# A change to a kernel

A Trainium2 kernel in Tile for eight cores. Each change is traced through the code before it is run; then its result is given, and at the end why.

## The inputs

From the reference program:

~~~python
D_MODEL = 1024
BATCH = 1
SEQ = 512
DEPTH = 1
CTX_LEN = 256
GRID_W = 64
H_A = 8
DK_A = 128
DV_A = 128
W_A = H_A * DV_A
QKV_A = 2 * H_A * DK_A + W_A
CONV_W = 5
H_B = 4
DQK_B = 128
DV_B = 256
W_B = H_B * DV_B
CHUNK = 64
EPS = 1e-6
COL_NAMES = ('a_q', 'a_k', 'a_v', 'a_z', 'a_beta', 'a_alpha',
             'b_q', 'b_k', 'b_v', 'b_o', 'b_z', 'b_i', 'b_f',
             'g_a', 'g_b')
COL_SIZES = (H_A * DK_A, H_A * DK_A, W_A, W_A, 2 * H_A, 2 * H_A,
             H_B * DQK_B, H_B * DQK_B, W_B, W_B, W_B, 2 * H_B, 2 * H_B,
             D_MODEL, D_MODEL)
COL_OFFSETS = tuple(int(o) for o in np.cumsum(COL_SIZES)[:-1])
N_COLS = int(sum(COL_SIZES))
kernel_name = 'hybrid_deltanet_mlstm_prefix_dit'
_drawn_inputs = setup_float32
def setup_float32(seed: int = 0) -> dict:
    key = jax.random.key(0)
    ks = jax.random.split(key, 20)
    f32 = jnp.float32
    def nrm(k, shape, s):
        return jax.random.normal(k, shape, f32) * s
    x = nrm(ks[0], (BATCH, SEQ, D_MODEL), 1.0)
    c = nrm(ks[1], (BATCH, D_MODEL), 1.0)
    ctx = nrm(ks[2], (BATCH, CTX_LEN, D_MODEL), 1.0)
    c_ctx = nrm(ks[3], (D_MODEL,), 1.0)
    ada_w = nrm(ks[4], (DEPTH, D_MODEL, 3 * D_MODEL), 0.5 * D_MODEL ** -0.5)
    ada_b = nrm(ks[5], (DEPTH, 3 * D_MODEL), 0.02)
    norm_g = 1.0 + nrm(ks[6], (DEPTH, D_MODEL), 0.02)
    w_in = nrm(ks[7], (DEPTH, D_MODEL, N_COLS), D_MODEL ** -0.5)
    conv_w = nrm(ks[8], (DEPTH, CONV_W, QKV_A), CONV_W ** -0.5)
    a_log = jnp.log(jax.random.uniform(ks[9], (DEPTH, 2, H_A), f32, 1.0, 16.0))
    dt = jnp.exp(jax.random.uniform(ks[10], (DEPTH, 2, H_A), f32,
                                    math.log(1e-3), math.log(1e-1)))
    dt_bias = dt + jnp.log(-jnp.expm1(-dt))
    norm_a_g = 1.0 + nrm(ks[11], (DEPTH, DV_A), 0.02)
    i_bias = nrm(ks[12], (DEPTH, 2, H_B), 0.1)
    f_bias = jnp.linspace(3.0, 6.0, H_B, dtype=f32) + nrm(ks[13], (DEPTH, 2, H_B), 0.1)
    norm_b_g = 1.0 + nrm(ks[14], (DEPTH, DV_B), 0.02)
    w_pa = nrm(ks[15], (DEPTH, W_A, D_MODEL), W_A ** -0.5)
    w_pb = nrm(ks[16], (DEPTH, W_B, D_MODEL), W_B ** -0.5)
    w_out = nrm(ks[17], (DEPTH, D_MODEL, D_MODEL), D_MODEL ** -0.5)
    final_g = 1.0 + nrm(ks[18], (D_MODEL,), 0.02)
    return {'x': x, 'c': c, 'ctx': ctx, 'c_ctx': c_ctx, 'ada_w': ada_w, 'ada_b': ada_b,
            'norm_g': norm_g, 'w_in': w_in, 'conv_w': conv_w, 'a_log': a_log,
            'dt_bias': dt_bias, 'norm_a_g': norm_a_g, 'i_bias': i_bias, 'f_bias': f_bias,
            'norm_b_g': norm_b_g, 'w_pa': w_pa, 'w_pb': w_pb, 'w_out': w_out,
            'final_g': final_g}
def setup_float32(seed=0):
    import zlib
    import numpy as np
    out = dict(_drawn_inputs(seed))
    spreads = {}
    factors = {'c_ctx': 3.429,
     'ada_b': 4.939,
     'norm_g': 8.0,
     'a_log': 2.745,
     'norm_a_g': 25.98,
     'i_bias': 33.117,
     'norm_b_g': 41.47,
     'final_g': 8.394}
    for name, (base, spread) in spreads.items():
        noise = np.random.default_rng([zlib.crc32(name.encode()), seed]).standard_normal(out[name].shape)
        drawn = base * np.exp(spread * noise) if base else spread * noise
        out[name] = __import__('jax').numpy.asarray(drawn.astype(out[name].dtype))
    for name, factor in factors.items():
        out[name] = (out[name] * factor).astype(out[name].dtype)
    return out
def setup_inputs():
    return {k: jnp.asarray(v).astype(jnp.bfloat16) for k, v in setup_float32(0).items()}
~~~

## The kernel

This version passes the check below. Parts that the changes do not touch are left out, as marked.

~~~python
import numpy as np, ml_dtypes
import concourse.bass as bass
from concourse import mybir
bf = mybir.dt.bfloat16
f32 = mybir.dt.float32
u16 = mybir.dt.uint16
A = mybir.AluOpType
AF = mybir.ActivationFunctionType
P = 128
G = [list(range(8))]
NEG = -1.0e30
EPS = 1e-6
# ... lines 13 to 21 left out
def _consts():
    i = np.arange(P)
    r, c = i[:, None], i[None, :]
    eye = (r == c)
# ... lines 26 to 38 left out
def kernel(tc, ins, outs):
# ... lines 40 to 43 left out
    PE, DV, ACT, PO, SP = nc.tensor, nc.vector, nc.scalar, nc.gpsimd, nc.sync
    def mm(out, lhsT, rhs, start=True, stop=True):
        return PE.matmul(out, lhsT=lhsT, rhs=rhs, start=start, stop=stop)
    def after(inst, earlier, sync=False):
        cls = mybir.DependencyClass.Sync if sync else mybir.DependencyClass.NoSync
        tc.add_manual_dep(inst.ins, earlier.ins.name, mybir.DependencyInfo(cls, mybir.DependencyReason.DATA), reason="order")
    LNEXP, SILU = "natural_log_exp_and_others", "silu_and_others"
    phases = []
    def phase(name):
        p = ACT.preload_act_table_set(name)
        if phases:
            for i in phases[-1][1]:
                after(p, i)
            after(p, phases[-1][0])
        phases.append((p, []))
    def act(out, in_, fn, **kw):
        i = ACT.activation(out, in_, fn, **kw)
        after(i, phases[-1][0])
# ... lines 62 to 69 stand in the diff
                "late": "late", "Cs": "six0", "Cb": "u0", "kth": "Wbk", "ktl": "Wbq",
# ... lines 71 to 77 stand in the diff
            return pjp.tile(list(shape), dt, name=nm, tag="pj")
        def pf(shape=(P, 512), dt=f32, nm="pf"):
            return pfp.tile(list(shape), dt, name=nm, tag="pf")
# ... lines 81 to 84 left out
        CB = S([P, 19, P], bf, "CB")
        CF = S([P, 3, P], f32, "CF")
# ... lines 87 to 132 left out
        ada2 = S([P, 8, P], bf, "ada2")
        gated.append(SP.dma_start(out=ada2[:], in_=adaw[:, :, own(2048)]))
        alg = S([P, 2], bf, "alg"); dtb = S([P, 2], bf, "dtb"); ibb = S([P, 2], bf, "ibb"); fbb = S([P, 2], bf, "fbb")
        nag = S([P, P], bf, "nag"); nbg = S([P, P], bf, "nbg"); fg = S([P, 512], bf, "fg"); xr = S([P, 512], bf, "xr")
        for t, nm in ((alg, "a_log"), (dtb, "dt_bias"), (ibb, "i_bias"), (fbb, "f_bias")):
# ... lines 138 to 143 left out
        def loadbig(name, src):
            wt = S([P, 8, 1024], bf, name)
            for q in range(4):
                gated.append(SP.dma_start(out=wt[:, 2 * q:2 * q + 2], in_=ins[src][0].rearrange("(k p) c -> p k c", p=P)[:, 2 * q:2 * q + 2]))
            return wt
        eye = CB[:, 0]
        U = [CB[:, 1], CB[:, 2]]
        V = [CB[:, 3], CB[:, 4]]
        NG = [CB[:, 5], CB[:, 6]]
        seq = [[0, 1, 2, 3, 4, 5], [1, 0, 5, 4, 3, 2]]
        ones = S([P, P], bf, "ones"); DV.memset(ones[:], 1.0)
        onesf = S([P, P], f32, "onesf"); DV.memset(onesf[:], 1.0)
        epsc = S([P, 1], f32, "epsc"); DV.memset(epsc[:], EPS)
# ... lines 157 to 165 left out
        with tc.collective(replica_groups=G, shared_outs=[ss8[:]], sems=1) as cc:
            (rs,) = cc.sems
            cc.remote_dma_broadcast_einops(ss8[:], ssx[:], remote_sem=rs, repeat="R p f -> S p R f")
            trig0 = cc.last_trigger
            cc.wait_inc(rs, 16, acquire=[ss8[:]])
# ... lines 171 to 187 left out
        def modcol(w, j, out):
            p = pj((P, 4))
            for k in range(8):
                mm(p[:], w[:, k], sc[:, k], k == 0, k == 7)
            DV.tensor_scalar(out, p[:, 0:2], RB[:, 1 + j:2 + j], None, A.add)
            DV.tensor_tensor(out, p[:, 2:4], out, A.add)
# ... lines 194 to 204 left out
        for v, (t0, n) in ((0, (2, 4)), (1, (0, 2))):
            px = pj((P, n * 128))
            for t in range(n):
# ... lines 208 to 210 left out
                mm(px[:, 128 * t:128 * t + 128], xl[:, t0 + t], eye, False, True)
            sl = slice(128 * t0, 128 * (t0 + n))
            act(hm[:, 0, sl], px[:], AF.Identity, bias=shf[:, v:v + 1], scale=sc1[:, v:v + 1])
            DV.scalar_tensor_tensor(uu[:, 0:n * 128], px[:], sc1[:, v:v + 1], hm[:, 0, sl], A.mult, A.subtract)
# ... lines 215 to 221 left out
        for q, dst in ((0, hT), (1, hTl)):
            with tc.collective(replica_groups=G, shared_outs=[dst[:]], sems=1) as cc:
                (rs,) = cc.sems
                cc.remote_dma_broadcast_einops(dst[:], hm[:, q], remote_sem=rs, repeat="R p f -> S p R f")
                trig.append(cc.last_trigger)
                cc.wait_inc(rs, 16, acquire=[dst[:]])
        dg = S([P, 15, P], bf, "dg")
        for j in (5, 6, 7, 8, 9, 10, 11, 12, 13, 14, 0, 1, 2, 3, 4):
            z0 = DV.tensor_scalar(dg[:, j], eye, RB[:, 4 + j:5 + j], None, A.mult)
            after(z0, last_hm)
        kraw = S([P, 776], bf, "kraw"); vraw = S([P, 776], bf, "vraw"); qraw = S([P, 516], bf, "qraw")
        for t, spots in ((kraw, (0, 258, 774)), (vraw, (0, 258, 774)), (qraw, (0, 514))):
# ... lines 234 to 240 stand in the diff
        eyeb = eye.unsqueeze(1).to_broadcast([P, 12, P])
        for l in range(7):
            z0 = DV.tensor_copy((zb[:, l] if l < 6 else Tb[:]).rearrange("p d c f -> p (d c) f"), eyeb)
            after(z0, last_hm)
        Uf = S([P, 2, P], f32, "Uf")
        DV.tensor_copy(Uf[:], CB[:, 1:3])
        warm = pf(nm="warm")
        for _ in range(12):
            mm(warm[:], eye, CB[:, 1:5].rearrange("p a b -> p (a b)"))
# ... lines 250 to 252 left out
        Wpa = loadbig("Wpa", "w_pa")
        DV.tensor_copy(Wz[:, :, 128:132].unsqueeze(3), S1[:].rearrange("p k (a h) -> p k a h", h=8)[:, :, :, bass.ds(vpid, 1)])
# ... lines 255 to 258 left out
        def gproj(w, src, out, evac):
            for k in range(8):
                mm(out, w[:, k], src(k), k == 0, k == 7)
                if k % 2:
                    if k == 7:
                        evac()
                    yield
        def run(g):
            for _ in g:
                pass
        fillers = []
        def fill(n):
            while n > 0 and fillers:
                try:
                    next(fillers[0])
# ... lines 274 to 279 stand in the diff
            p = pool((P, 512), nm=nm)
            yield from gproj(W[nm], lambda k: hT[:, k, ho:ho + n], p[:, 0:n], lambda: DV.tensor_copy(raw[:, ro:ro + n], p[:, 0:n]))
        def gconv(raw, dst, tap, base, do, n, pool=pj):
            p2 = pool((P, 512), nm="cv")
            for j in range(5):
                mm(p2[:, 0:n], dg[:, tap + j], raw[:, base + j:base + j + n], j == 0, j == 4)
                if j == 2:
                    yield
            act(dst[:, do:do + n], p2[:, 0:n], AF.Silu)
            yield
        Gc = S([P, 6, 4], f32, "Gc")
        pg_ = pj((P, 6, 4), nm="pgc")
# ... lines 292 to 295 left out
        run(gin("ak", kraw, 2, 0, 256))
        run(gin("ak", kraw, 262, 256, 512))
        def softplus_parts(y, name):
            ab = S([P, 6, 2], f32, "ab" + name); l1 = S([P, 6, 2], f32, "l1" + name)
            DV.scalar_tensor_tensor(ab[:], y, -1.0, y, A.mult, A.max)
            act(ab[:], ab[:], AF.Exp, scale=-1.0)
            act(l1[:], ab[:], AF.Ln, bias=onesf[:, 0:1])
            return l1
        Ya = S([P, 6, 2], f32, "Ya")
        DV.tensor_tensor(Ya[:], Gc[:, :, 2:4], dtb[:].unsqueeze(1).to_broadcast([P, 6, 2]), A.add)
        l1 = softplus_parts(Ya[:], "a")
        nA = S([P, 2], f32, "nA")
        act(nA[:], alg[:], AF.Exp)
# ... lines 309 to 311 left out
        DV.tensor_tensor(gg[:], gg[:], nA[:].unsqueeze(1).to_broadcast([P, 6, 2]), A.mult)
        ghi = S([P, 6, 2], bf, "ghi"); glo = S([P, 6, 2], bf, "glo")
        DV.tensor_copy(ghi[:], gg[:])
        DV.tensor_tensor(glo[:], gg[:], ghi[:], A.subtract)
        beta = S([P, 6, 2], f32, "beta")
        DV.tensor_scalar(beta[:], Gc[:, :, 0:2], -1.0, 80.0, A.mult, A.min)
        act(beta[:], beta[:], AF.Exp)
        DV.tensor_scalar(beta[:], beta[:], 1.0, None, A.add)
        DV.reciprocal(beta[:], beta[:])
        gvh = S([P, 2, 6, P], bf, "gvh"); gvl = S([P, 2, 6, P], bf, "gvl")
        for d in range(2):
# ... lines 323 to 332 stand in the diff
            for s, lh in enumerate((U[d], V[d], ones[:])):
                o = pn[:, 6 * (2 * s + d):6 * (2 * s + d) + 6]
                mm(o, lh, ghi[:, :, d], True, False)
                mm(o, lh, glo[:, :, d], False, True)
        eg = S([P, 3, 2, 6], f32, "eg")
        act(eg[:].rearrange("p a b c -> p (a b c)"), pn[:, 0:36], AF.Exp)
        E = S([P, 2, 6, P], bf, "E")
        for d in range(2):
            for h in range(2):
                p = pj((P, 3, P), nm="E")
                for i in range(3):
                    mm(p[:, i], U[d], gvh[:, d, 3 * h + i], True, False)
                    mm(p[:, i], U[d], gvl[:, d, 3 * h + i], False, True)
                act(E[:, d, 3 * h:3 * h + 3], p[:], AF.Exp)
        pk = pj((P, 16), nm="pk")
# ... lines 348 to 351 left out
        act(lnr[:, 0:6], pk[:, 0:6], AF.Ln, bias=epsc[:])
        act(rkq[:, 0:6], lnr[:, 0:6], AF.Exp, scale=-0.5)
        act(irk[:], lnr[:, 0:6], AF.Exp, scale=0.5)
        rk = rkq[:, 0:6]
        rkb = rk.unsqueeze(2).to_broadcast([P, 6, 2])
# ... lines 357 to 360 left out
        pkk = [pj((P, 3, P), nm="kk") for _ in range(2)]
        for c in range(6):
            mm(pkk[c // 3][:, c % 3], kc[:, 128 * c:128 * c + 128], kc[:, 128 * c:128 * c + 128])
# ... lines 364 to 385 stand in the diff
        qd = S([P, 2, 512], bf, "qd")
        rq = S([P, 4], f32, "rq")
# ... lines 388 to 392 left out
        def g_if():
            DV.tensor_copy(Wb[:, :, 384:388].unsqueeze(3), S2[:].rearrange("p k (a h) -> p k a h", h=4)[:, :, :, bass.ds(vhead, 1)])
            pif = pf((P, 6, 4), nm="pif")
            for t in range(6):
                for k in range(8):
                    mm(pif[:, t], tokpart(k, t), Wb[:, k, 384:388], k == 0, False)
                for k in range(8):
                    mm(pif[:, t], hTl[:, k, 128 * t:128 * t + 128], Wb[:, k, 384:388], False, k == 7)
                yield
            DV.tensor_copy(Mc[:], pif[:])
            DV.tensor_tensor(Yb[:], Mc[:, :, 2:4], fbb[:].unsqueeze(1).to_broadcast([P, 6, 2]), A.add)
            DV.tensor_tensor(ig[:], Mc[:, :, 0:2], ibb[:].unsqueeze(1).to_broadcast([P, 6, 2]), A.add)
            l1b = softplus_parts(Yb[:], "b")
            DV.scalar_tensor_tensor(lf[:], Yb[:], 0.0, l1b[:], A.min, A.subtract)
            for d in range(2):
                for n in range(1, 6):
                    c, cp = seq[d][n], seq[d][n - 1]
                    DV.tensor_tensor(lfp[:, c, d:d + 1], lfp[:, cp, d:d + 1], lf[:, cp, d:d + 1], A.add)
        def g_kt():
            p = pf((P, 6, P), bf, nm="kt")
            for t in range(6):
                PE.transpose(p[:, t], kc[:, 128 * t:128 * t + 128], eye)
                if t % 3 == 2:
                    if t == 5:
                        DV.tensor_copy(kt[:], p[:])
                        for c in (0, 1, 2, 5, 3, 4):
                            for d in range(2):
                                PO.tensor_scalar(KQ[:, d, c, 0], kt[:, c], ckd[:, c, d:d + 1], None, A.mult)
                        for c in range(6):
                            for d in range(2):
                                if c < 3:
                                    DV.tensor_scalar(KV[:, d, c, 0], kt[:, c], cke[:, c, d:d + 1], None, A.mult)
                                else:
                                    ACT.activation(KV[:, d, c, 0], kt[:, c], AF.Copy, scale=cke[:, c, d:d + 1])
                    yield
        def g_vt():
            p = pf((P, 6, P), bf, nm="vt")
            for t in range(6):
                PE.transpose(p[:, t], vc[:, 128 * t:128 * t + 128], eye)
                if t % 3 == 2:
                    if t == 5:
                        DV.tensor_copy(vt[:], p[:])
                        for c in range(6):
                            for d in range(2):
                                if c in (1, 5):
                                    ACT.activation(KV[:, d, c, 1], vt[:, c], AF.Copy, scale=cvb[:, c, d:d + 1])
                                else:
                                    DV.tensor_scalar(KV[:, d, c, 1], vt[:, c], cvb[:, c, d:d + 1], None, A.mult)
                    yield
        def g_q():
            yield from gin("aq", qraw, 2, 256, 512, pool=pf)
        def g_cq():
            yield from gconv(qraw, qc, 0, 0, 0, 512, pool=pf)
            DV.tensor_tensor(qsq[:], qc[:], qc[:], A.mult)
            for d in range(2):
                DV.tensor_tensor(qd[:, d], qc[:], EB[:, d].rearrange("p a b -> p (a b)"), A.mult)
        def g_kq():
            pq_ = pf((P, 16), nm="pq")
            for t in range(4):
                mm(pq_[:, t:t + 1], qsq[:, 128 * t:128 * t + 128], ones[:, 0:1])
            DV.tensor_copy(rq[:], pq_[:, 0:4])
            p = pf((P, 4, P), nm="kq")
            for i in range(4):
                mm(p[:, i], kc[:, 256 + 128 * i:384 + 128 * i], qc[:, 128 * i:128 * i + 128])
            for i in range(4):
                for d in range(2):
                    DV.scalar_tensor_tensor(KQ[:, d, 2 + i, 1], p[:, i], rk[:, 2 + i:3 + i], ET[:, d, i], A.mult, A.mult)
            yield
        kT = S([P, 768], bf, "kT"); qT = S([P, 512], bf, "qT")
        klo = S([P, 768], bf, "klo"); qlo = S([P, 512], bf, "qlo")
        def g_bqk(wn, hi, lo, o, n):
            p = pf((P, n), nm=wn)
            for q, hh in enumerate((hT, hTl)):
                for k in range(8):
# ... lines 467 to 472 left out
                    if k % 2 or n == 512:
                        if q and k == 7:
                            ACT.copy(hi[:, o:o + n], p[:])
# ... lines 476 to 488 stand in the diff
            pb = pf((P, 2, 6), nm="pb")
            for d in range(2):
                mm(pb[:, d], Uf[:, d], lf[:, :, d], True, False)
# ... lines 492 to 543 stand in the diff
                for i in range(4):
                    act(e[:, d, i], nMd[:, d, i], AF.Exp, bias=aa[:, 2 + i, d:d + 1])
            yield
        inter = ex[:, 8:16].rearrange("p (i d) -> p i d", d=2)
        vb = S([P, 6, P], bf, "vb")
        def g_bv():
            for t in range(6):
                p = pf((P, P), nm="bv")
                for k in range(8):
                    mm(p[:], tokpart(k, t), Wb[:, k, 0:128], k == 0, k == 7)
                    if k == 3:
                        yield
                ACT.copy(vb[:, t], p[:])
                yield
        zs = S([P, 4, P], bf, "zs")
        zb2 = S([P, 4, P], bf, "zb2"); ob = S([P, 4, P], f32, "ob")
        gsend = S([P, 8, 2, 64], bf, "gsend")
        def g_za():
            for t in range(4):
                p = pf((P, P), nm="za")
                for k in range(8):
                    mm(p[:], hT[:, k, 256 + 128 * t:384 + 128 * t], Wz[:, k, 0:128], k == 0, k == 7)
                    if k == 3:
                        yield
                act(zs[:, t], p[:], AF.Silu)
                yield
        def g_oz():
            for t in range(4):
                p = pf((P, 256), nm="boz")
                for k in range(8):
                    mm(p[:], hP[:, k, 128 * t:128 * t + 128], Wb[:, k, 128:384], k == 0, k == 7)
                    if k % 2 and k < 7:
                        yield
                act(ob[:, t], p[:, 0:128], AF.Tanh, scale=0.5)
                act(zb2[:, t], p[:, 128:256], AF.Silu)
                yield
        def g_g():
            for i, nm in enumerate(("ga", "gb")):
                p = pf(nm=nm)
                tg = S([P, 512], f32, "tg%d" % i)
                def evac():
                    act(tg[:], p[:], AF.Tanh, scale=0.5)
                    DV.tensor_scalar(gsend[:, :, i], tg[:].rearrange("p (s t) -> p s t", t=64), 0.5, 0.5, A.mult, A.add)
                for k in range(8):
                    mm(p[:], W[nm][:, k], hT[:, k, 256:768], k == 0, k == 7)
                    if k == 7:
                        evac()
                    yield
        def steps(g, n):
            for _ in range(n):
                try:
                    next(g)
                except StopIteration:
                    return
                yield
        def switch(name):
# ... lines 600 to 612 stand in the diff
            return t.rearrange("p c (n u b) -> p c n u b", u=2, b=b)[:, :, :, par]
        def half1(t, par, b):
            return t.rearrange("p (n u b) -> p n u b", u=2, b=b)[:, :, par]
        def zstep(l, d):
            b = 1 << l
            pz = 1 - d
            z = pj((P, 6, 64), nm="z")
            for c in range(6):
                mm(z[:, c].rearrange("p (n b) -> p n b", b=b), An[:, d, c], half1(eye if l == 0 else TT[:, d, c], pz, b))
            msk = half1(lvm[:, l, d], pz, b).unsqueeze(1).to_broadcast([P, 6, 64 // b, b])
            DV.copy_predicated(half(zb[:, l, d], pz, b), msk, z[:].rearrange("p c (n b) -> p c n b", b=b))
        def tstep(l, d):
# ... lines 625 to 627 left out
            if l:
                pt = pj((P, 6, 64), nm="ptT")
                for c in range(6):
                    mm(pt[:, c].rearrange("p (n b) -> p n b", b=b), Tb[:, d, c], half1(zl[:, c], pz, b))
                ACT.copy(half(TT[:, d], pz, b), pt[:].rearrange("p c (n b) -> p c n b", b=b))
            pq = pj((P, 6, 64), nm="ptN")
            for c in range(6):
# ... lines 635 to 652 stand in the diff
        z7 = S([P, 6, 64], bf, "z7")
        for d in range(2):
# ... lines 655 to 660 stand in the diff
        for d in range(2):
            lo = H[d]
            for c in range(6):
                mm(x7[lo, c], Tb[lo, d, c, lo], z7[lo, c])
        for d in range(2):
            (DV.tensor_copy if d else ACT.copy)(TT[H[d], d, :, H[1 - d]], x7[H[d]])
        fill(3)
        wu = S([P, 2, 6, 2, P], bf, "wu")
        for c in (0, 1, 5, 2, 3, 4):
            p = pj((P, 2, 2, P), nm="wu")
            for d in range(2):
                mm(p[:, d].rearrange("p a b -> p (a b)"), TT[:, d, c], KV[:, d, c].rearrange("p a b -> p (a b)"))
            if c in (1, 2, 4):
                DV.tensor_scalar(wu[:, :, c], p[:], irk[:, c:c + 1], None, A.mult)
            else:
                ACT.activation(wu[:, :, c], p[:], AF.Copy, scale=irk[:, c:c + 1])
            if c in (5, 3):
                fill(1)
        MT = S([P, 2, 6, P], bf, "MT"); Qt = S([P, 2, 6, P], bf, "Qt")
        Sd = S([P, 2, 6, P], bf, "Sd")
        def mq(n):
            p = pj((P, 2, 256), nm="MQ")
            for d in range(2):
                c = seq[d][n]
# ... lines 685 to 690 left out
            for d in range(2):
                c = seq[d][n]
                if n < 5:
                    DV.scalar_tensor_tensor(MT[:, d, c], eye, eg[:, 2, d, c:c + 1], p[:, d, 0:128], A.mult, A.subtract)
            return p
        def qtil(n, p):
            for d in range(2):
                c = seq[d][n]
                DV.tensor_tensor(Qt[:, d, c], qd[:, d, 128 * (c - 2):128 * (c - 2) + 128], p[:, d, 128:256], A.subtract)
        def sstep(n):
            p = pj((P, 2, P), nm="Sd")
            for d in range(2):
                c = seq[d][n]
                mm(p[:, d], KQ[:, d, c, 0], wu[:, d, c, 1], True, n == 0)
                if n > 0:
                    mm(p[:, d], MT[:, d, c], Sd[:, d, n], False, True)
            ACT.copy(Sd[:, :, n + 1], p[:])
        sstep(0)
        m1 = mq(1)
        fill(2)
        sstep(1)
        pm_ = mq(2)
        fill(2)
        qtil(2, pm_)
        for n in range(2, 5):
            sstep(n)
            pm_ = mq(n + 1)
            fill(3)
            qtil(n + 1, pm_)
        fill(2)
        po = pj((P, 4, P), nm="po")
        for i in range(4):
            c = 2 + i
            for d in range(2):
# ... lines 725 to 733 stand in the diff
            mm(p_qk[:, i], kT[:, ks], qT[:, qs], True, False)
            mm(p_qk[:, i], kT[:, ks], qlo[:, qs], False, False)
            mm(p_qk[:, i], klo[:, ks], qT[:, qs], False, True)
        kth = S([P, 6, P], bf, "kth"); ktl = S([P, 6, P], bf, "ktl")
        for src, dst in ((kT, kth), (klo, ktl)):
            p = pj((P, 6, P), bf, nm="kthl")
# ... lines 740 to 745 stand in the diff
        wl = wblk[:, 3072:4096].rearrange("p (d i t) -> p d i t", d=2, t=P)
        VW = [S([P, 5, 130], bf, "VW%d" % d) for d in range(2)]
        for d in range(2):
            w = ex[:, 16 + 5 * d:21 + 5 * d]
            DV.tensor_copy(VW[d][:, :, 128], w)
            DV.tensor_tensor(VW[d][:, :, 129], w, VW[d][:, :, 128], A.subtract)
            for n in range(5):
                if d == 0:
                    DV.tensor_scalar(VW[d][:, n, 0:128], vb[:, seq[d][n]], w[:, n:n + 1], None, A.mult)
                else:
                    ACT.activation(VW[d][:, n, 0:128], vb[:, seq[d][n]], AF.Copy, scale=w[:, n:n + 1])
        for d in range(2):
            DV.tensor_tensor(wf[:, d], p_qk[:], e[:, d], A.mult)
            ACT.copy(wh[:, d], wf[:, d])
        fill(6)
        Cs = S([P, 2, 5, 130], f32, "Cs")
        for n in range(5):
            p = pj((P, 2, 130), nm="Cs")
            for d in range(2):
                c = seq[d][n]
# ... lines 766 to 772 left out
            fill(2)
        Cb = S([P, 2, 4, P], bf, "Cb")
        nn = S([P, 2, 4], f32, "nn"); nhl = S([P, 2, 4, 2], bf, "nhl")
        for d in range(2):
            ACT.copy(Cb[:, d], Cs[:, d, 1:5, 0:128])
        DV.tensor_tensor(nn[:], Cs[:, :, 1:5, 128], Cs[:, :, 1:5, 129], A.add)
        DV.tensor_copy(nhl[:, :, :, 0], nn[:])
        DV.tensor_tensor(nhl[:, :, :, 1], nn[:], nhl[:, :, :, 0], A.subtract)
        for d in range(2):
            DV.tensor_tensor(wl[:, d], wf[:, d], wh[:, d], A.subtract)
# ... lines 783 to 789 stand in the diff
                mm(pa[:, i], qT[:, 128 * i:128 * i + 128], Cb[:, d, n])
            pab.append((pa, pb_))
        pden = pj((P, 2, 2, 4, 2), nm="pden")
        for d in range(2):
            for i in range(4):
                qs = slice(128 * i, 128 * i + 128)
                n = seq[d].index(2 + i) - 2
# ... lines 797 to 804 left out
        DV.tensor_tensor(dn2[:], den[:], em[:].rearrange("p i d -> p d i"), A.max)
        DV.scalar_tensor_tensor(den[:], den[:], -1.0, dn2[:], A.mult, A.max)
# ... lines 807 to 849 stand in the diff
            cc.remote_dma_broadcast_einops(ssall[:], ssb[:], remote_sem=rs, repeat="R p f -> S p R f")
            cc.wait_inc(rs, 16, acquire=[ssall[:]])
        ssp = S([P, 2, 5], f32, "ssp")
        DV.tensor_copy(ssp[:].unsqueeze(1), ssall[:].rearrange("p (h u) f -> p h u f", u=2)[:, bass.ds(vhead, 1)])
        rb = S([P, 4], f32, "rb")
        DV.tensor_tensor(rb[:], ssp[:, 0, 0:4], ssp[:, 1, 0:4], A.add)
        act(rb[:], rb[:], AF.Ln, bias=epsc[:], scale=1.0 / 256)
        act(rb[:], rb[:], AF.Exp, scale=-0.5)
        DV.scalar_tensor_tensor(gzb, ob[:], 1.0, zb2[:], A.add, A.mult)
        nbh = S([P, P], f32, "nbh")
        DV.tensor_scalar(nbh[:], nbg[:], 0.5, None, A.mult)
        DV.tensor_tensor(gzb, gzb, nbh[:].unsqueeze(1).to_broadcast([P, 4, P]), A.mult)
        yb = S([P, 4, P], bf, "yb")
        pyb = pj((P, 4, P), bf)
        for i in range(4):
            DV.scalar_tensor_tensor(yb[:, i], hb[:, i], rb[:, i:i + 1], gzb[:, i], A.mult, A.mult)
# ... lines 866 to 879 stand in the diff
            p = pj((P, 8, 64))
            for n in range(8):
                for k in range(8):
                    mm(p[:, n], w[:, k, 128 * n:128 * n + 128], r[:, k], k == 0, k == 7)
            t = S([P, 8, 64], f32, "yt%d" % i)
            DV.tensor_tensor(t[:], p[:], grecv[:, :, i], A.mult)
# ... lines 886 to 890 left out
        pg = pj()
        for h in range(2):
            for q in range(4):
                mm(pg[64 * h:64 * h + 64, 128 * q:128 * q + 128], gcol[:, 4 * h + q:4 * h + q + 1].to_broadcast([P, 64]), eye)
        gate = S([P, 512], f32, "gate")
        ACT.copy(gate[:], pg[:])
        pout = pj()
        for k in range(8):
            for h in range(2):
                mm(pout[64 * h:64 * h + 64, :], yT[:, k], Wo[:, k, 512 * h:512 * h + 512], k == 0, k == 7)
# ... lines 901 to 906 left out
        pf = pj((P, 1))
# ... lines 908 to 914 left out
        with tc.collective(replica_groups=G, shared_outs=[fall[:]], sems=1) as cc:
            (rs,) = cc.sems
            cc.remote_dma_broadcast_einops(fall[:], fin[:], remote_sem=rs, repeat="R p f -> S p R f")
            cc.wait_inc(rs, 16, acquire=[fall[:]])
# ... lines 919 to 925 left out
~~~

## The check

Each version is built for the chip and then run in the instruction-level simulator with its race detector on. The run must end, and the outputs must be finite and agree with the reference within bounds. A version can fail by a data race, a semaphore race, a deadlock, NaN or inf, wrong values, a read of memory that it has not written, or a refusal by the build. The simulator fills memory that was never written with NaN and refuses most reads of bytes that still belong to an earlier tile. Tile gives a tile its slot at its first write; tiles of one tag take their slots in the order in which the code first writes them, while other ready work may be reordered; a deadlock over slots is found when the kernel is built. The race detector takes semaphore waits and drains, with what follows from them, as order. Queue order serves between TensorE's matmuls and transposes, except in the row-tile case below; on another engine it does not order a compute instruction's write after an earlier compute instruction's read, whatever the distance. It also counts as data races, when nothing orders them, two engines on one PSUM bank and 32-partition quadrant, reads included; two matmuls from different row tiles of one tiling mode into one bank and quadrant; and two Pool instructions in which different Q7 cores both read or both write the same 16 partitions, the cores being counted from each operand's start partition. A wait on an engine's compute instruction covers its earlier compute instructions. Most reads of SBUF or PSUM bytes last written under another tensor's name are refused, padding included.

## Change 1, to the kernel above

~~~diff
--- before.py
+++ after.py
@@ -62,8 +62,8 @@
         phases[-1][1].append(i)
         return i
     sb_cm = tc.sbuf_pool(name="sb", bufs=1)
-    pj_cm = tc.psum_pool(name="pj", bufs=6)
-    pf_cm = tc.psum_pool(name="pf", bufs=2)
+    pj_cm = tc.psum_pool(name="pj", bufs=5)
+    pf_cm = tc.psum_pool(name="pf", bufs=3)
     with sb_cm as sb, pj_cm as pjp, pf_cm as pfp, tc.manual_schedule(engines={mybir.EngineType.PE}):
         TAGS = {"hTl": "hl", "wblk": "hl", "zb": "zbwo", "Wpb": "zbwo", "hT": "hw", "Wo": "hw",
                 "ada": "six0", "KV": "six0", "hP": "hpf", "fall": "hpf",
@@ -71,7 +71,7 @@
                 "VW0": "ksq", "VW1": "kraw", "klo": "vraw", "qlo": "qraw",
                 "gvh": "t3a", "MT": "t3a", "gvl": "t3b", "Qt": "t3b", "E": "t3c", "Sd": "t3c", "junk4": "t3c",
                 "kt": "xs", "vt": "xh", "arow": "hm", "Wa3": "six1", "wu": "six1", "uu": "j0", "tg0": "j0", "yb": "j0", "tg1": "j1", "ybs": "j1",
-                "ET": "u0", "EB": "u1", "gz": "u1", "dg": "dgn", "yt1": "eaa", "ob": "eaa", "Uf": "ufn", "nbh": "ufn"}
+                "ET": "u0", "EB": "u1", "oa": "u1", "dg": "dgn", "yt1": "eaa", "ob": "eaa", "Uf": "ufn", "nbh": "ufn"}
         def S(shape, dt, name):
             return sb.tile(shape, dt, name=name, tag=TAGS.get(name, name))
         def pj(shape=(P, 512), dt=f32, nm="pj"):
@@ -234,7 +234,7 @@
             for s in spots:
                 w = 4 if s == 258 else 2
                 DV.memset(t[:, s:s + w], 0.0)
-        acol = S([P, 6, 64], f32, "acol")
+        acol = S([P, 2, 32], f32, "acol")
         DV.memset(acol[:], 0.0)
         zb = S([P, 6, 2, 6, P], bf, "zb")
         Tb = S([P, 2, 6, P], bf, "Tb")
@@ -274,6 +274,13 @@
                     n -= 1
                 except StopIteration:
                     fillers.pop(0)
+        def a2a(src, name):
+            dst = S([P, 8, 64], bf, name)
+            with tc.collective(replica_groups=G, shared_outs=[dst[:]], sems=1) as cc:
+                (rs,) = cc.sems
+                cc.remote_dma_broadcast_einops(dst[:], src, remote_sem=rs, rearrange="R p S f -> S p R f")
+                cc.wait_inc(rs, 16, acquire=[dst[:]])
+            return dst
         kc = S([P, 768], bf, "kc"); vc = S([P, 768], bf, "vc"); qc = S([P, 512], bf, "qc")
         ksq = S([P, 768], bf, "ksq"); qsq = S([P, 512], bf, "qsq")
         def gin(nm, raw, ro, ho, n, pool=pj):
@@ -323,10 +330,11 @@
             for gsrc, gdst in ((ghi, gvh), (glo, gvl)):
                 DV.tensor_tensor(gdst[:, d], V[d].unsqueeze(1).to_broadcast([P, 6, P]), gsrc[:, :, d:d + 1].to_broadcast([P, 6, P]), A.mult)
         phase(SILU)
+        run(gin("av", vraw, 2, 0, 256))
         run(gconv(kraw, kc, 5, 0, 0, 256))
         run(gconv(kraw, kc, 5, 260, 256, 512))
         DV.tensor_tensor(ksq[:], kc[:], kc[:], A.mult)
-        run(gin("av", vraw, 2, 0, 256))
+        run(gin("av", vraw, 262, 256, 512, pool=pf))
         phase(LNEXP)
         pn = pj((P, 64), nm="pn")
         for d in range(2):
@@ -364,22 +372,26 @@
         for d in range(2):
             for c in range(6):
                 DV.scalar_tensor_tensor(An[:, d, c], pkk[c // 3][:, c % 3], nb2[:, c, d:d + 1], E[:, d, c], A.mult, A.mult)
-        run(gin("av", vraw, 262, 256, 512, pool=pf))
         ET = S([P, 2, 4, P], bf, "ET"); EB = S([P, 2, 4, P], bf, "EB")
-        for d in range(2):
-            p = pf((P, 4, P), nm="ET")
-            for i in range(4):
-                mm(p[:, i], gvh[:, d, 2 + i], U[d], True, False)
-                mm(p[:, i], gvl[:, d, 2 + i], U[d], False, False)
-                mm(p[:, i], eye, NG[d], False, True)
-            act(ET[:, d], p[:], AF.Exp)
-            p = pf((P, 4, P), nm="EB")
-            for i in range(4):
-                mm(p[:, i], ghi[:, 2 + i, d:d + 1].to_broadcast([P, P]), U[d], True, False)
-                mm(p[:, i], glo[:, 2 + i, d:d + 1].to_broadcast([P, P]), U[d], False, True)
-            act(EB[:, d], p[:], AF.Exp)
         DV.scalar_tensor_tensor(cke[:], nb2[:], -1.0, eg[:, 0].rearrange("p d c -> p c d"), A.mult, A.mult)
         DV.tensor_tensor(ckd[:], eg[:, 1].rearrange("p d c -> p c d"), rkb, A.mult)
+        def g_et():
+            for d in range(2):
+                p = pf((P, 4, P), nm="ET")
+                for i in range(4):
+                    mm(p[:, i], gvh[:, d, 2 + i], U[d], True, False)
+                    mm(p[:, i], gvl[:, d, 2 + i], U[d], False, False)
+                    mm(p[:, i], eye, NG[d], False, True)
+                    if i == 1:
+                        yield
+                act(ET[:, d], p[:], AF.Exp)
+                yield
+                p = pf((P, 4, P), nm="EB")
+                for i in range(4):
+                    mm(p[:, i], ghi[:, 2 + i, d:d + 1].to_broadcast([P, P]), U[d], True, False)
+                    mm(p[:, i], glo[:, 2 + i, d:d + 1].to_broadcast([P, P]), U[d], False, True)
+                act(EB[:, d], p[:], AF.Exp)
+                yield
         kt = S([P, 6, P], bf, "kt"); vt = S([P, 6, P], bf, "vt")
         KV = S([P, 2, 6, 2, P], bf, "KV")
         KQ = S([P, 2, 6, 2, P], bf, "KQ")
@@ -476,13 +488,16 @@
                             DV.tensor_tensor(lo[:, o:o + n], p[:], hi[:, o:o + n], A.subtract)
                         yield
         bc = S([P, 6, 2], f32, "bc"); aa = S([P, 6, 2], f32, "aa")
-        arow = S([64, 768], f32, "arow")
+        arow = S([64, P], f32, "arow"); rowx = S([1, 64], f32, "rowx"); mpc = S([64, 1], f32, "mpc")
+        DV.memset(rowx[:], 0.0)
+        zero6 = S([1, 6], f32, "zero6")
+        DV.memset(zero6[:], 0.0)
         late = S([P, 4, 512], f32, "late")
         nMd = late[:, 0:2].rearrange("p d (i t) -> p d i t", t=P)
         hb = late[:, 2].rearrange("p (i t) -> p i t", t=P)
         gzb = late[:, 3].rearrange("p (i t) -> p i t", t=P)
         Mcb = S([P, 2, 6], f32, "Mcb")
-        Mcol = S([P, 4, 2], f32, "Mcol"); mcol = S([P, 4, 2], f32, "mcol"); em = S([P, 4, 2], f32, "em")
+        Mcol = S([P, 4, 2], f32, "Mcol"); Mrv = S([P, 4], f32, "Mrv"); mcol = S([P, 4, 2], f32, "mcol"); em = S([P, 4, 2], f32, "em")
         ex = S([P, 36], f32, "ex"); exa = S([P, 36], f32, "exa")
         e = S([P, 2, 4, P], f32, "e")
         def g_sc1():
@@ -492,52 +507,60 @@
                 mm(pb[:, d], onesf[:], lfp[:, :, d], False, True)
             DV.tensor_copy(bc[:], pb[:].rearrange("p d c -> p c d"))
             DV.tensor_tensor(aa[:], ig[:], bc[:], A.subtract)
-            DV.tensor_copy(acol[:].rearrange("p c (d z) -> p c d z", z=32)[:, :, :, 0], aa[:])
+            DV.tensor_copy(acol[:, 0, 0:6], aa[:, :, 0])
+            DV.tensor_copy(acol[:, 1, 0:2], aa[:, 0:2, 1][:, ::-1])
+            DV.tensor_copy(acol[:, 1, 2:6], aa[:, 2:6, 1][:, ::-1])
             yield
         def g_sc2():
-            for n0, n1 in ((0, 2), (2, 6)):
-                pr = pf((P, 512), nm="pr")
-                for n in range(n0, n1):
-                    for d in range(2):
-                        mm(pr[32 * d:32 * d + 32, 128 * (n - n0):128 * (n - n0) + 128], acol[:, seq[d][n], 32 * d:32 * d + 32], CF[:, d])
-                    if n % 2:
-                        if n == n1 - 1:
-                            ACT.copy(arow[:, 128 * n0:128 * n1], pr[0:64, 0:128 * (n1 - n0)])
+            pr = pf((64, P), nm="pr")
+            for d in range(2):
+                mm(pr[32 * d:32 * d + 32], acol[:, d], CF[:, d])
+            DV.tensor_copy(arow[:], pr[:])
+            DV.tensor_tensor_scan(arow[:], arow[:], arow[:], NEG, A.max, A.max)
+            yield
+        def g_sc3():
+            pr2 = pf((1, 64), nm="pr2")
+            mm(pr2[:], arow[:, 127:128], CF[0:64, 0, 0:64])
+            for d in range(2):
+                DV.tensor_tensor_scan(rowx[:, 32 * d + 1:32 * d + 7], pr2[:, 32 * d:32 * d + 6], zero6[:], 0.0, A.max, A.max)
+            yield
+        def g_sc4():
+            pmp = pf((64, 1), nm="pmp")
+            mm(pmp[:], rowx[:], onesf[0:1, 0:1])
+            pmc = pf((P, 2, 6), nm="pmc")
+            mm(pmc[:], onesf[0:1, :], rowx[:].rearrange("p (d n) -> p d n", d=2)[:, :, 1:7])
+            DV.tensor_copy(mpc[:], pmp[:])
+            DV.tensor_scalar(arow[:], arow[:], mpc[:], None, A.max)
+            DV.tensor_copy(Mcb[:], pmc[:])
+            yield
+        def g_sc5():
+            pmt = pf((P, 64), nm="pmt")
+            mm(pmt[:], arow[:], CF[0:64, 0, 0:64])
+            DV.tensor_copy(Mcol[:, :, 0], pmt[:, 2:6])
+            DV.tensor_copy(Mrv[:], pmt[:, 34:38][:, ::-1])
+            yield
+            for d in range(2):
+                pM = pf((P, 4, P), nm="pM")
+                for i in range(4):
+                    n = seq[d].index(2 + i)
+                    row = arow[:] if d == 0 else arow[:, ::-1]
+                    mm(pM[:, i], CF[0:64, 0, 32 * d + n:32 * d + n + 1].to_broadcast([64, P]), row)
+                    if i % 2:
+                        if i == 3:
+                            DV.scalar_tensor_tensor(nMd[:, d], NG[d].unsqueeze(1).to_broadcast([P, 4, P]), 1.0, pM[:], A.mult, A.subtract)
                         yield
-            DV.tensor_tensor_scan(arow[:], arow[:], arow[:], 0.0, A.max, A.max)
-        def g_sc3():
-            for d in range(2):
-                row = arow[32 * d:32 * d + 1, 256:768]
-                if d == 1:
-                    row = row[:, ::-1]
-                pM = pf(nm="pM")
-                mm(pM[:], onesf[32 * d:32 * d + 1, :], row)
-                DV.scalar_tensor_tensor(nMd[:, d], NG[d].unsqueeze(1).to_broadcast([P, 4, P]), 1.0, pM[:].rearrange("p (a b) -> p a b", b=P), A.mult, A.subtract)
-                yield
-                psm = pf((P, 64), nm="psm")
-                mm(psm[:, 16:22], onesf[32 * d:32 * d + 1, :], arow[32 * d:32 * d + 1, 127:768:128])
-                for i in range(4):
-                    n0 = 256 + 128 * i if d == 0 else 640 - 128 * i
-                    mm(psm[:, i:i + 1], arow[32 * d:32 * d + 1, n0:n0 + 128], onesf[32 * d:32 * d + 1, 0:1])
-                DV.tensor_copy(Mcol[:, :, d], psm[:, 0:4])
-                DV.tensor_copy(Mcb[:, d], psm[:, 16:22])
-                yield
-        def g_sc4():
+        def g_sc6():
             prv = pf((P, 4), nm="prv")
-            mm(prv[:], CF[:, 1], Mcol[:, :, 1])
+            mm(prv[:], CF[:, 1], Mrv[:])
             DV.tensor_copy(Mcol[:, :, 1], prv[:])
             DV.tensor_tensor(mcol[:], Mcol[:], bc[:, 2:6], A.add)
             DV.tensor_scalar(exa[:, 0:8].rearrange("p (i d) -> p i d", d=2), mcol[:], -1.0, 80.0, A.mult, A.min)
             for d in range(2):
                 Mp = Mcb[:, d, 1:5] if d == 0 else Mcb[:, d, 1:5][:, ::-1]
                 DV.tensor_tensor(exa[:, 8 + d:16:2], Mp, Mcol[:, :, d], A.subtract)
-                if d == 0:
-                    DV.tensor_tensor(exa[:, 16:21], aa[:, 0:5, 0], Mcb[:, 0, 0:5], A.subtract)
-                else:
-                    DV.tensor_tensor(exa[:, 21:23], aa[:, 0:2, 1][:, ::-1], Mcb[:, 1, 0:2], A.subtract)
-                    DV.tensor_tensor(exa[:, 23:26], aa[:, 3:6, 1][:, ::-1], Mcb[:, 1, 2:5], A.subtract)
-                DV.tensor_tensor(exa[:, 26 + 5 * d:30 + 5 * d], Mcb[:, d, 0:4], Mcb[:, d, 1:5], A.subtract)
-                DV.memset(exa[:, 30 + 5 * d:31 + 5 * d], 0.0)
+            DV.tensor_tensor(exa[:, 16:26].rearrange("p (d n) -> p d n", d=2), acol[:, :, 0:5], Mcb[:, :, 0:5], A.subtract)
+            DV.memset(exa[:, 26:36], 0.0)
+            DV.tensor_tensor(exa[:, 26:36].rearrange("p (d n) -> p d n", d=2)[:, :, 0:4], Mcb[:, :, 0:4], Mcb[:, :, 1:5], A.subtract)
             act(ex[:], exa[:], AF.Exp)
             DV.tensor_scalar(em[:], ex[:, 0:8].rearrange("p (i d) -> p i d", d=2), 128.0 ** 0.5, None, A.mult)
             for d in range(2):
@@ -600,13 +623,13 @@
             phase(name)
             return
             yield
-        run(g_if())
-        phase(SILU)
         g1 = g_bqk("bk", kT, klo, 0, 256)
         g2 = g_bqk("bk", kT, klo, 256, 512)
         g3 = g_bqk("bq", qT, qlo, 0, 512)
-        fillers += [gconv(vraw, vc, 10, 0, 0, 256, pool=pf), gconv(vraw, vc, 10, 260, 256, 512, pool=pf), g_kt(), g_sc1(), g_q(), g_sc2(), g_cq(), g_vt(), g1, steps(g2, 4),
-                    switch(LNEXP), g_sc3(), g_kq(), steps(g2, 8), g_sc4(), steps(g2, 99), g3, g_bv(), switch(SILU), g_g(), g_za(), g_oz()]
+        fillers += [g_et(), g_kt(), g_if(), g_q(), g_sc1(), steps(g1, 4), g_sc2(), switch(SILU),
+                    gconv(vraw, vc, 10, 0, 0, 256, pool=pf), gconv(vraw, vc, 10, 260, 256, 512, pool=pf), g_cq(),
+                    g_sc3(), steps(g1, 2), g_sc4(), steps(g1, 99), g_vt(), switch(LNEXP), g_sc5(), steps(g2, 2), g_sc6(), g_kq(), steps(g2, 99), switch(SILU),
+                    g3, g_bv(), g_g(), g_za(), g_oz()]
         lvm = CB[:, 7:19].rearrange("p (l d) c -> p l d c", d=2).bitcast(u16)
         TT = zb[:, 0]
         def half(t, par, b):
@@ -635,18 +658,16 @@
                 mm(pq[:, c].rearrange("p (n b) -> p n b", b=b), zl[:, c], half1(eye if l == 0 else Tb[:, d, c], pt_, b))
             ACT.copy(half(Tb[:, d], pt_, b), pq[:].rearrange("p c (n b) -> p c n b", b=b))
         zstep(0, 0)
+        fill(1)
         for l in range(6):
-            if l:
-                fill(2)
-            else:
-                fill(4)
+            zstep(l, 1)
             tstep(l, 0)
-            zstep(l, 1)
-            fill(2)
+            fill(2 if l else 3)
+            if l < 5:
+                zstep(l + 1, 0)
             tstep(l, 1)
             if l < 5:
-                zstep(l + 1, 0)
-        fill(1)
+                fill(2)
         H = (slice(0, 64), slice(64, 128))
         z7p = pj((P, 6, 64), nm="z7")
         x7 = pj((P, 6, 64), nm="x7")
@@ -655,6 +676,8 @@
             lo, hi = H[d], H[1 - d]
             for c in range(6):
                 mm(z7p[lo, c], An[hi, d, c, lo], TT[hi, d, c, hi])
+            if d == 0:
+                fill(1)
         for d in range(2):
             (DV.tensor_copy if d else ACT.copy)(z7[H[d]], z7p[H[d]])
         fill(3)
@@ -725,9 +748,33 @@
                 n = seq[d].index(c)
                 mm(po[:, i], KQ[:, d, c, 1], wu[:, d, c, 1], d == 0, False)
                 mm(po[:, i], Qt[:, d, c], Sd[:, d, n], False, d == 1)
-        while len(fillers) > 3:
-            fill(1)
         junk3 = S([P, P], bf, "junk3")
+        oa = S([P, 4, P], f32, "oa")
+        ACT.copy(oa[:], po[:])
+        ssb = S([P, 5], f32, "ssb")
+        fill(999)
+        grecv = S([P, 8, 2, 64], bf, "grecv")
+        with tc.collective(replica_groups=G, shared_outs=[grecv[:]], sems=1) as cc:
+            (rs,) = cc.sems
+            cc.remote_dma_broadcast_einops(grecv[:].rearrange("p r a t -> p r (a t)"), gsend[:].rearrange("p r a t -> p r (a t)"), remote_sem=rs, rearrange="R p S f -> S p R f")
+            cc.wait_inc(rs, 16, acquire=[grecv[:]])
+        gcl = S([P, 2], f32, "gcl")
+        modcol(ada2, 2, gcl[:])
+        DV.tensor_copy(ssb[:, 4:5], gcl[:, 0:1])
+        Wpb = loadbig("Wpb", "w_pb")
+        Wo = loadbig("Wo", "w_out")
+        phase(LNEXP)
+        DV.tensor_tensor(zs[:], zs[:], nag[:].unsqueeze(1).to_broadcast([P, 4, P]), A.mult)
+        ssa = S([P, 4], f32, "ssa")
+        act(rq[:], rq[:], AF.Ln, bias=epsc[:])
+        act(rq[:], rq[:], AF.Exp, scale=-0.5)
+        DV.tensor_scalar(rq[:], rq[:], 128.0 ** -0.5, None, A.mult)
+        for i in range(4):
+            ACT.activation(junk3[:], oa[:, i], AF.Square, scale=rq[:, i:i + 1], accum_out=ssa[:, i:i + 1])
+        ra = S([P, 4], f32, "ra")
+        act(ra[:], ssa[:], AF.Ln, bias=epsc[:], scale=1.0 / 128)
+        act(ra[:], ra[:], AF.Exp, scale=-0.5)
+        DV.tensor_tensor(ra[:], ra[:], rq[:], A.mult)
         p_qk = pj((P, 4, P), nm="qk")
         for i in range(4):
             ks, qs = slice(256 + 128 * i, 384 + 128 * i), slice(128 * i, 128 * i + 128)
@@ -740,6 +787,14 @@
             for c in range(6):
                 PE.transpose(p[:, c], src[:, 128 * c:128 * c + 128], eye)
             ACT.copy(dst[:], p[:])
+        ya = S([P, 4, P], bf, "ya")
+        pya = pf((P, 4, P), bf, nm="pya")
+        for i in range(4):
+            DV.scalar_tensor_tensor(ya[:, i], oa[:, i], ra[:, i:i + 1], zs[:, i], A.mult, A.mult)
+            PE.transpose(pya[:, i], ya[:, i], eye)
+        yas = S([P, 512], bf, "yas")
+        DV.tensor_copy(yas[:], pya[:].rearrange("p a b -> p (a b)"))
+        yar = a2a(yas[:].rearrange("p (s t) -> p s t", t=64), "yar")
         wblk = S([P, 4096], bf, "wblk")
         wf = wblk[:, 0:2048].bitcast(f32).rearrange("p (d i t) -> p d i t", d=2, t=P)
         wh = wblk[:, 2048:3072].rearrange("p (d i t) -> p d i t", d=2, t=P)
@@ -783,7 +838,7 @@
         fill(6)
         pab = []
         for d in range(2):
-            pa = pj((P, 4, P), nm="pa"); pb_ = pj((P, 4, P), nm="pb")
+            pa = pj((P, 4, P), nm="pa"); pb_ = pf((P, 4, P), nm="pb")
             for i in range(4):
                 n = seq[d].index(2 + i) - 2
                 mm(pb_[:, i], wh[:, d, i], vb[:, 2 + i])
@@ -807,43 +862,11 @@
         rd = S([P, 2, 4], f32, "rd"); rdi = S([P, 2, 4], f32, "rdi")
         DV.reciprocal(rd[:], den[:])
         DV.tensor_tensor(rdi[:], rd[:], inter.rearrange("p i d -> p d i"), A.mult)
-        ssb = S([P, 5], f32, "ssb")
         for i in range(4):
             ACT.activation(hb[:, i], pab[0][0][:, i], AF.Copy, scale=rdi[:, 0, i:i + 1])
             for pp, rr in ((pab[0][1], rd[:, 0]), (pab[1][0], rdi[:, 1]), (pab[1][1], rd[:, 1])):
                 DV.scalar_tensor_tensor(hb[:, i], pp[:, i], rr[:, i:i + 1], hb[:, i], A.mult, A.add)
             ACT.activation(junk3[:], hb[:, i], AF.Square, accum_out=ssb[:, i:i + 1])
-        fill(999)
-        grecv = S([P, 8, 2, 64], bf, "grecv")
-        with tc.collective(replica_groups=G, shared_outs=[grecv[:]], sems=1) as cc:
-            (rs,) = cc.sems
-            cc.remote_dma_broadcast_einops(grecv[:].rearrange("p r a t -> p r (a t)"), gsend[:].rearrange("p r a t -> p r (a t)"), remote_sem=rs, rearrange="R p S f -> S p R f")
-            cc.wait_inc(rs, 16, acquire=[grecv[:]])
-        gcl = S([P, 2], f32, "gcl")
-        modcol(ada2, 2, gcl[:])
-        DV.tensor_copy(ssb[:, 4:5], gcl[:, 0:1])
-        Wpb = loadbig("Wpb", "w_pb")
-        Wo = loadbig("Wo", "w_out")
-        phase(LNEXP)
-        gz = S([P, 4, P], f32, "gz")
-        DV.tensor_tensor(gz[:], zs[:], nag[:].unsqueeze(1).to_broadcast([P, 4, P]), A.mult)
-        ssa = S([P, 4], f32, "ssa")
-        act(rq[:], rq[:], AF.Ln, bias=epsc[:])
-        act(rq[:], rq[:], AF.Exp, scale=-0.5)
-        DV.tensor_scalar(rq[:], rq[:], 128.0 ** -0.5, None, A.mult)
-        for i in range(4):
-            ACT.activation(junk3[:], po[:, i], AF.Square, scale=rq[:, i:i + 1], accum_out=ssa[:, i:i + 1])
-        ra = S([P, 4], f32, "ra")
-        act(ra[:], ssa[:], AF.Ln, bias=epsc[:], scale=1.0 / 128)
-        act(ra[:], ra[:], AF.Exp, scale=-0.5)
-        DV.tensor_tensor(ra[:], ra[:], rq[:], A.mult)
-        ya = S([P, 4, P], bf, "ya")
-        pya = pj((P, 4, P), bf, nm="pya")
-        for i in range(4):
-            DV.scalar_tensor_tensor(ya[:, i], po[:, i], ra[:, i:i + 1], gz[:, i], A.mult, A.mult)
-            PE.transpose(pya[:, i], ya[:, i], eye)
-        yas = S([P, 512], bf, "yas")
-        DV.tensor_copy(yas[:], pya[:].rearrange("p a b -> p (a b)"))
         ssall = S([P, 8, 5], f32, "ssall")
         with tc.collective(replica_groups=G, shared_outs=[ssall[:]], sems=1) as cc:
             (rs,) = cc.sems
@@ -866,14 +889,6 @@
             PE.transpose(pyb[:, i], yb[:, i], eye)
         ybs = S([P, 8, 64], bf, "ybs")
         DV.tensor_copy(ybs[:].rearrange("p s w -> p w s"), pyb[:].rearrange("p a b -> p (a b)").rearrange("p (w s) -> p w s", s=8))
-        def a2a(src, name):
-            dst = S([P, 8, 64], bf, name)
-            with tc.collective(replica_groups=G, shared_outs=[dst[:]], sems=1) as cc:
-                (rs,) = cc.sems
-                cc.remote_dma_broadcast_einops(dst[:], src, remote_sem=rs, rearrange="R p S f -> S p R f")
-                cc.wait_inc(rs, 16, acquire=[dst[:]])
-            return dst
-        yar = a2a(yas[:].rearrange("p (s t) -> p s t", t=64), "yar")
         ybr = a2a(ybs[:], "ybr")
         yy = []
         for r, w, i in ((yar, Wpa, 0), (ybr, Wpb, 1)):
~~~

### Trace

1. Inventory, in diff order.
 - Pools: pj 6→5 banks, pf 2→3.
 - Tags: "gz" leaves "u1" and "oa" joins EB there.
 - acol shrinks to [P,2,32].
 - a2a is moved up.
 - The av projections are moved, the second into pf.
 - ET/EB become the generator g_et.
 - arow shrinks to [64,P]; new small tiles: rowx, mpc, zero6, Mrv.
 - g_sc1 to g_sc6 replace g_sc1 to g_sc4.
 - The filler list is rebuilt.
 - The zstep/tstep loop and its fills are reordered, and one fill(1) is added at z7.
 - po is copied to oa; fill(999), the gsend exchange and the A-branch tail move ahead of p_qk.
 - pb_ and pya use pf.

2. Does `pf` still name the allocator at `pya = pf(...)` and `pb_ = pf(...)`? The rebinding `pf = pj((P, 1))` comes later, after pout, so both calls reach the allocator.

3. PSUM totals 5+3 = 8 banks, the chip's count. The pj peak near the end is pa twice plus pden, which is three, since po is released by `ACT.copy(oa[:], po[:])`. In pf, g1 holds one bank across g_sc4, where pmp and pmc are both live: 1+2 = 3, which fits. In g_kq, pq_ and p are live beside g2's held bank: again 3.

4. Scan chain.
 - acol[:, 1, 0:2] takes chunks 1,0 and 2:6 takes 5,4,3,2, matching `seq[1]`. Columns 6..31 are zero from `DV.memset(acol[:], 0.0)`, so both 32-row outputs of pr are finite, and arow's 64 rows are all written.
 - `DV.tensor_tensor_scan(rowx[:, 32 * d + 1:32 * d + 7], pr2..., zero6...)` has one PSUM input and one SBUF input, within VectorE's limit of one PSUM tensor input. rowx[0] and rowx[32] stay 0, the old initial value.
 - pmp then gives the maximum before chunk n and pmc the maximum after it.
 - The constant CF[:,0] is built in omitted lines. Its use fits an identity, and CF[:,1] fits a reversal.
 - Mrv from 34:38 reversed gives chunks 2..5, and prv flips time as before. For pM with d=1, i=0, n is 5 and the row is reversed, the old index 767−t.
 - exa[:, 16:26] becomes acol minus Mcb, with the same five chunks per direction.

5. Activation phases. The list begins under LNEXP, so g_et's Exp and g_if's softplus are in set. switch(SILU) precedes the gconvs, switch(LNEXP) precedes g_sc6's Exp, and switch(SILU) precedes za/oz. No `act` falls in the wrong phase.

6. Tag order. klo shares vraw's slot, and its first write is g1's eighth step (q=1, k=7). steps(g1,4) and steps(g1,2) stop at six, and the rest run after both vraw convolutions. qlo follows g_cq, which reads qraw. gvh and gvl are read by g_et, the first filler, before MT and Qt.

7. The fillers are now the only writers of several operands, so their position must be counted. `fill` spends one unit per yield; StopIteration pops without spending. Yields and running totals:
 - g_et 3 per d: 6
 - g_kt at t=2,5: 8
 - g_if 6: 14
 - g_q, k=1,3,5,7: 18
 - g_sc1: 19
 - steps(g1,4): 23
 - g_sc2: 24
 - two gconvs at 2 each: 28
 - g_cq 2: 30
 - g_sc3: 31
 - steps(g1,2): 33
 - g_sc4: 34
 - rest of g1, 2 of 8: 36
 - g_vt at t=2,5: 38

8. Units granted before the wu loop.
 - `fill(1)` after zstep(0,0): 1.
 - `fill(2 if l else 3)`: 3 at l=0 and 2 at each of l=1..5, 13 in all; total 14.
 - `if l < 5: fill(2)`: 10; total 24.
 - z7's `if d == 0: fill(1)`: 25.
 - `fill(3)` after the z7 copies: 28.
 - `fill(3)` after the TT copies: 31.
 The old run(g_if()) ahead of the list is gone and its six units are now inside the list, as are g_et's six.

9. Is KV complete at 31? The first trip is c=0: `mm(p[:, d]..., TT[:, d, c], KV[:, d, c].rearrange("p a b -> p (a b)"))` reads both halves, KV[:,d,0,0] and KV[:,d,0,1]. Half 0 is written in g_kt at unit 8. Half 1 is written only in g_vt, under `if t == 5`, reached at unit 38. At unit 31 the head of the list is g_sc3, just yielded, and g_vt has not begun.
 The middle trip c=5 is followed by `fill(1)`, unit 32, and c=3 by unit 33. The last trip, c=4, still runs before g_vt. So all six trips read an unwritten half.

10. Could an omitted line grant the seven missing units? In the span from the filler list to wu the only omission is three lines of tstep, whose printed body needs `b`, `pz`, `pt_` and `zl` defined there. Every fill in the printed region is counted. The old order reached g_vt's end at unit 18 (2+2+2+1+4+3+2+2) with 33 granted before wu, so the fault is new.

11. Can the scheduler rescue it? A dependency goes from earlier traced accesses to later ones. When wu's matmul is traced, no write of KV[..., 1] exists, so no wait is created; the later g_vt writes become writes after this read. PE is also under `manual_schedule`, so vt's transposes follow wu's matmuls on its queue.
 KV has its slot since g_kt, under tag "six0", which "ada" used before. The unwritten half therefore holds ada's bytes, or NaN fill beyond them. Under the check that is a read of bytes belonging to an earlier tile or never written. No slot cycle arises: KV is already placed, and wu's own PSUM is drained by DV/ACT.

12. Later counts: qd follows g_cq (unit 31) and qtil(2) runs at 37, in order. KQ[...,1] from g_kq lands at 38+5+2+1+1 = 47, and po comes at 33+2+2+9+2 = 48, in order. EB's last read is before oa, and gsend is filled by fill(999).

13. Weighing: one fault was found, and it holds on every schedule: wu consumes KV's value half before g_vt writes it. The forecast is that the simulator refuses that read at wu's first chunk. A NaN propagated onward is the lesser possibility.

Verdict before the run: it reads memory that it has not written, or goes out of bounds (chance of passing: 4 in 100).

### Result

The version read memory that it had not written, or went out of bounds.

~~~text
concourse.bass_interp.WorkerFailure: Worker process crashed during simulation: 1 (exit code 1), 2 (exit code 1), 3 (exit code 1), 4 (exit code 1), 5 (exit code 1), 6 (exit code 1), 7 (exit code 1), 8 (exit code 1)
Worker 1 raised RuntimeError: Attempt to read data for sbuf tensor KV_588 (id: 90) accessed memory that's potentially conflicting with
- ada_111 (line 76, id: 8)
(The other workers' errors are in this exception's `raised`, and on stderr.)
~~~

## Trying a fix

Steps 9 to 11 found it: wu's `KV[:, d, c]` reads half 1, so KV_588 meets ada_111 in "six0". `g_vt()` must end by unit 31. The new list likewise leaves `g_kq()` at 47, while mq(2) likely reads KQ half 1 at 35; both move after their inputs.

~~~diff
--- before.py
+++ after.py
@@ -628,6 +628,6 @@
         g3 = g_bqk("bq", qT, qlo, 0, 512)
         fillers += [g_et(), g_kt(), g_if(), g_q(), g_sc1(), steps(g1, 4), g_sc2(), switch(SILU),
-                    gconv(vraw, vc, 10, 0, 0, 256, pool=pf), gconv(vraw, vc, 10, 260, 256, 512, pool=pf), g_cq(),
-                    g_sc3(), steps(g1, 2), g_sc4(), steps(g1, 99), g_vt(), switch(LNEXP), g_sc5(), steps(g2, 2), g_sc6(), g_kq(), steps(g2, 99), switch(SILU),
+                    gconv(vraw, vc, 10, 0, 0, 256, pool=pf), gconv(vraw, vc, 10, 260, 256, 512, pool=pf), g_vt(), g_cq(), g_kq(),
+                    g_sc3(), steps(g1, 2), g_sc4(), steps(g1, 99), switch(LNEXP), g_sc5(), steps(g2, 2), g_sc6(), steps(g2, 99), switch(SILU),
                     g3, g_bv(), g_g(), g_za(), g_oz()]
         lvm = CB[:, 7:19].rearrange("p (l d) c -> p l d c", d=2).bitcast(u16)
~~~

After the two gconvs at 28, g_vt ends at 30, g_cq at 32 and g_kq at 33, against 31 before wu, 35 before mq(2) and 37 before qtil(2). In pf, g1's held bank plus pq_ and p make three. The moved generators need no particular activation set except g_cq, which stays under SILU. The risk left is in code the first fault hid: the new scan chain and the early A tail. Chance of passing: 80 in 100.

The patched version passed the check.

The run confirms that the reordered list passes; the patched version was not run on a chip. It cures the fault by tracing g_vt's writes before wu's reads, and keeps every part of the change, giving up only the later places of g_vt and g_kq. Moving g_kq rests on a guess at mq's left-out lines, and no run tested that move alone. By the counts, twelve more units before wu would also have put both writers ahead of their readers (not run).

## Why change 1 failed

Tile builds its waits from access history, so a read traced before its writer gets no wait. Before the change the value half of KV was complete at unit 18 with 33 granted ahead of wu, which protected the same lines. A chip would be harmed: SBUF would supply ada's old bytes to wu, giving wrong numbers (not run).

The trace in hindsight. Steps 7 to 9 decided it, and their counts hold on recount. The message settles step 11's alternative: bytes of an earlier tile, not NaN fill.

Step 12's units are right in "KQ[...,1] from g_kq lands at 38+5+2+1+1 = 47, and po comes at 33+2+2+9+2 = 48, in order", but its conclusion is likely false, because po is likely not the first reader: mq(2) runs at unit 35, and qtil takes `p[:, d, 128:256]` from it. mq's matmuls are left out, so this rests on that slice, and no run showed that fault. The kernel before the change had g_kq at 35 and mq(2) at 37. The patched version has g_kq at 33, before 35.

Step 1 is inexact in two places that do not bear on the verdict. The second av projection already used pf and only changes place. Of the A-branch tail, ya, pya, yas and the yar exchange stand after p_qk, not ahead of it.

To carry over. When work moves into or within a filler list, count yields up to each generator's last write and fills up to the first reader of each half, including readers earlier than the obvious one. A write after a generator's last yield, such as g_cq's `qd`, runs only when the next unit is granted.
